# A change to a kernel

A Trainium2 kernel in Tile. Each change is traced through the code before it is run; then its result is given, and at the end why.

## The inputs

From the reference program:

~~~python
D_MODEL = 1024
BATCH = 1
SEQ = 256
DEPTH = 2
CTX_LEN = 256
GRID_W = 64
Q_BLOCK = 128
ROPE_THETA = 10000.0
NORM_EPS = 1e-6
HY_WIDTH = D_MODEL // 4
HY_SHORT = 3
HY_EMB = 33
HY_FILTER_HIDDEN = 64
HY_FAST_DECAY = 0.3
HY_SLOW_DECAY = 1.5
HY_DECAY_TARGET = 1e-2
DIFF_HEADS = 4
DIFF_WIDTH = D_MODEL // 4
DIFF_V_DIM = DIFF_WIDTH // DIFF_HEADS
DIFF_QK_DIM = DIFF_V_DIM // 2
GQA_HEAD_DIM = 64
GQA_WIDTH = D_MODEL // 2
GQA_HEADS = GQA_WIDTH // GQA_HEAD_DIM
GQA_KV_HEADS = GQA_HEADS // 4
GQA_REP = GQA_HEADS // GQA_KV_HEADS
MIX_WIDTH = HY_WIDTH + DIFF_WIDTH + GQA_WIDTH
OFF_DQ = 3 * HY_WIDTH
OFF_DK = OFF_DQ + 2 * DIFF_HEADS * DIFF_QK_DIM
OFF_DV = OFF_DK + 2 * DIFF_HEADS * DIFF_QK_DIM
OFF_GQ = OFF_DV + DIFF_WIDTH
OFF_GK = OFF_GQ + GQA_WIDTH
OFF_GV = OFF_GK + GQA_KV_HEADS * GQA_HEAD_DIM
IN_COLS = OFF_GV + GQA_KV_HEADS * GQA_HEAD_DIM
IN_SPLITS = [OFF_DQ, OFF_DK, OFF_DV, OFF_GQ, OFF_GK, OFF_GV]
D_FF = 256 * math.ceil(8 * D_MODEL / 3 / 256)
~~~

The reference program's inputs, by name, type and shape:

~~~text
x: float32 [1, 256, 1024]
c: float32 [1, 1024]
ctx: float32 [1, 256, 1024]
c_ctx: float32 [1024]
w_ada: float32 [2, 1024, 6144]
b_ada: float32 [2, 6144]
g_mix: float32 [2, 1024]
g_ffn: float32 [2, 1024]
w_in: float32 [2, 1024, 2304]
w_out: float32 [2, 1024, 1024]
hy_conv_w: float32 [2, 3, 768]
hy_conv_b: float32 [2, 768]
hy_w1: float32 [2, 33, 64]
hy_b1: float32 [2, 64]
hy_w2: float32 [2, 64, 64]
hy_b2: float32 [2, 64]
hy_w3: float32 [2, 64, 512]
hy_freq: float32 [2, 64]
hy_skip: float32 [2, 256]
diff_lq1: float32 [2, 32]
diff_lk1: float32 [2, 32]
diff_lq2: float32 [2, 32]
diff_lk2: float32 [2, 32]
diff_subln: float32 [2, 64]
gqa_qnorm: float32 [2, 64]
gqa_knorm: float32 [2, 64]
ffn_wg: float32 [1, 1024, 2816]
ffn_wu: float32 [1, 1024, 2816]
ffn_wd: float32 [1, 2816, 1024]
moe_router: float32 [1, 1024, 8]
moe_wg: float32 [1, 8, 1024, 3584]
moe_wu: float32 [1, 8, 1024, 3584]
moe_wd: float32 [1, 8, 3584, 1024]
g_final: float32 [1024]
~~~

## The kernel

This version passes the check below. Parts that the changes do not touch are left out, as marked.

~~~python
import math
from contextlib import ExitStack
import numpy as np
import concourse.bass as bass
import concourse.tile as tile
from concourse import mybir
from concourse._compat import with_exitstack
F32 = mybir.dt.float32
F32R = mybir.dt.float32r
I32 = mybir.dt.int32
AF = mybir.ActivationFunctionType
OP = mybir.AluOpType
AX = mybir.AxisListType
PSUM = bass.MemoryType.PSUM
D = 1024
KC = D // 128
SEQ = 256
DEPTH = 2
HY = 256
DFF = 2816
NE = 8
DFFE = 3584
EPS = 1e-6
DH, DQK, DV = 4, 32, 64
GH, GKV, GD = 8, 2, 64
OFF_DQ, OFF_DK, OFF_DV, OFF_GQ, OFF_GK = 768, 1024, 1280, 1536, 2048
R_CW, R_CB, R_SKIP, R_SUB, R_B1, R_B2, R_FREQ, R_GM, R_GF, R_BA = 0, 18, 24, 26, 27, 28, 29, 30, 38, 46
R_ALL = 94
MAGIC = 12582912.0
TWO_PI_HI = 6.28125
# ... lines 31 to 43 stand in the diff
    V, S, G, PE = nc.vector, nc.scalar, nc.gpsimd, nc.tensor
    def show(name, ap):
        if dbg is not None and name in dbg:
            nc.sync.dma_start(dbg[name], ap)
    def show4(name, aps):
        if dbg is not None and name in dbg:
            for t, ap in enumerate(aps):
                nc.sync.dma_start(dbg[name][:, t], ap)
    dr = ctx.enter_context(tc.tile_pool(name="spill", bufs=1, space=bass.MemoryType.DRAM))
    kq = ctx.enter_context(tc.tile_pool(name="keep", bufs=1))
    pa = ExitStack()
    kp = pa.enter_context(tc.tile_pool(name="consts", bufs=1))
    psum = pa.enter_context(tc.tile_pool(name="psum", bufs=2, space=PSUM))
    def bank(group, dt=F32):
        return psum.tile([128, 512], dt, name="ps" + group, tag=group, bufs=4 if group == "a" else 2)
    def run(g):
        for _ in g:
            pass
    def merge(*streams):
        done = [0] * len(streams)
        while True:
            left = [(done[j] / n, j) for j, (_, n) in enumerate(streams) if done[j] < n]
            if not left:
                break
            j = min(left)[1]
            next(streams[j][0], None)
            done[j] += 1
        for g, _ in streams:
# ... lines 72 to 75 left out
    def fr(ap):
        return ap.bitcast(F32)
# ... lines 78 to 84 left out
    identr = kq.tile([128, 128], F32R, name="identr")
    V.tensor_copy(identr, kc1[:, 0:128])
    nhalf = kq.tile([128, 16], F32, name="nhalf")
    V.memset(nhalf, -0.5)
    cst = kp.tile([128, KC, 32], F32, name="cst")
    V.memset(cst, 0.0)
    rT, gn, lam = [], [], []
    for i in range(DEPTH):
        rT.append(kp.tile([128, 128], F32, name=f"rT{i}"))
        ps = bank("t")
        PE.transpose(ps[:, 0:128], rows[:, i], ident)
# ... lines 96 to 100 left out
    def head_params():
        nc.sync.dma_start(vecs, I["p_vecs"].rearrange("(o l) c -> o l c", o=1).to_broadcast([128, 2, 256]))
        nc.sync.dma_start(rope, I["k_rope"].rearrange("(t p) c -> p t c", p=128))
        for i in range(DEPTH):
            V.tensor_scalar(vecs[:, i, 0:64], vecs[:, i, 0:64], -GD ** -0.5, None, op0=OP.mult)
            gn.append(vecs[:, i, 0:128].rearrange("p (a d) -> p a d", a=2))
            lam.append(kp.tile([128, 1], F32, name=f"lam{i}"))
# ... lines 108 to 116 left out
    def filters():
        with tc.tile_pool(name="flt", bufs=1) as fp:
# ... lines 119 to 132 left out
            for j in range(4):
# ... lines 134 to 136 left out
                S.activation(t[:, 0], raw, AF.Copy)
                G.tensor_sub(t[:, 1], raw, fr(t[:, 0]))
                dft.append(t)
                yield
            a = feat
            for w, r in ((w1.rearrange("k l n -> k (l n)"), R_B1), (w2, R_B2)):
                ps = bank("s")
                PE.matmul(ps[:, 0:256], w, a, start=True, stop=True)
                y = fp.tile([128, 256], F32, name="y", tag="hh")
                k = fp.tile([128, 256], F32, name="k", tag="hl")
# ... lines 147 to 149 left out
                G.tensor_scalar(k, k, MAGIC, None, op0=OP.subtract)
# ... lines 151 to 156 left out
            for i in range(DEPTH):
                o = slice(64 * i, 64 * i + 64)
                hd = []
                for t in range(2):
                    ps = bank("s")
                    PE.matmul(ps, a[o, 128 * t:128 * t + 128], w3[o], start=True, stop=True)
                    hd.append(fp.tile([128, 512], F32, name="hd", tag="hd", bufs=2))
                    V.tensor_mul(hd[t], ps, dec[:, t])
                    yield
                Hf[i] = dr.tile([128, 2, 2, 256], F32, name=f"hf{i}")
                for j in range(2):
# ... lines 168 to 173 left out
                    hh = fp.tile([128, 2, 256], F32R, name="hh", tag="hh")
                    hl = fp.tile([128, 2, 256], F32R, name="hl", tag="hl")
# ... lines 176 to 189 left out
    wp = pa.enter_context(tc.tile_pool(name="w", bufs=2))
    wk = pa.enter_context(tc.tile_pool(name="wk", bufs=2))
    up = pa.enter_context(tc.tile_pool(name="up", bufs=1))
# ... lines 193 to 196 left out
    def wload(src, a, b, raw=None):
        raw = wraw(src, a, b) if raw is None else raw
        hi = wp.tile([128, a, b], F32R, name="whi", tag="whi")
        lo = wp.tile([128, a, b], F32R, name="wlo", tag="wlo")
# ... lines 201 to 203 left out
    def rows_k(w, c0, n, k0=0, k1=KC):
        return w[128 * k0:128 * k1, c0:c0 + n].rearrange("(k p) n -> p k n", p=128)
    def mm3(ps, l, r, first, last):
        PE.matmul(ps, l[0], r[0], start=first, stop=False)
        PE.matmul(ps, l[0], r[1], start=False, stop=False)
        PE.matmul(ps, l[1], r[0], start=False, stop=last)
    held, ada_tag = {}, ["t"]
# ... lines 211 to 225 left out
    def ada_cols(i, v, r=None, *pool, hbs=(0, 1)):
        yield from ada_part(i, v, *pool, hbs=hbs)
        adp = held.pop((i, v)) if 1 in hbs else held[i, v]
        ps = bank("t")
        k0, k1 = 4 * hbs[0], 4 * hbs[-1] + 4
# ... lines 231 to 252 left out
    def ada_sum(i, v, n, then, *args):
        acc = [wk.tile([128, D], F32, name="acc", tag="aTl" if s else "aTh") for s in range(n)]
        for k in range(KC):
            for hb in range(2):
                sl = slice(512 * hb, 512 * hb + 512)
                raw = wk.tile([128, 512], F32, name="raw", tag="t2k", bufs=4)
                c0 = D * v + 512 * hb
# ... lines 260 to 269 left out
    def sum_cols(i, v, acc, ones, r=None):
        n = len(acc)
        ps = bank("t")
# ... lines 273 to 293 left out
    def load_x(s):
        xs = [wk.tile([128, D], F32, name="xn", tag="aTl" if s else "aTh") for _ in range(2)]
# ... lines 296 to 298 left out
    def normed(H, s, xs=None):
        ss = wk.tile([128, 2, 2], F32, name="ss", tag="ss", bufs=2)
        rs = wk.tile([128, 2], F32, name="rs", tag="rs", bufs=2)
        if xs is None:
            srcs = H[2 * s:2 * s + 2]
            xs = [wk.tile([128, D], F32, name="xn", tag="aTl" if s else "aTh") for _ in range(2)]
        else:
            srcs = xs
        for hb in range(2):
            for t in range(2):
                sq = wk.tile([128, 512], F32, name="sq", tag="e", bufs=5)
# ... lines 310 to 317 left out
        ps = bank("ts"[k2 % 2])
# ... lines 319 to 333 left out
        for s, xs in enumerate(xss):
            for k2 in range(KC // 2):
                modulate(s, turn_x(xs, k2), k2, col_a, col_b, uh, ul)
    def xblock(u, w, c0, n, tiles, take, pst=None, done=0):
# ... lines 338 to 340 left out
        for k0 in range(done, KC, kc):
            hi, lo = wload(rows_k(w, c0, n, k0, k0 + kc), kc, n)
# ... lines 343 to 365 left out
    def evac(dst, src):
        evac_n[0] += 1
        if evac_n[0] % 2:
            S.activation(dst, src, AF.Copy)
        else:
            V.tensor_copy(dst, src)
# ... lines 372 to 383 left out
        ps = bank("t")
        for c in range(nk):
            PE.transpose(ps[:, 128 * c:128 * c + 128], a[:, 128 * c:128 * c + 128], ident)
        at = half_of("aTh")
# ... lines 388 to 403 left out
    def mixer(i, u, streams, pools, begun, first, extra):
# ... lines 405 to 408 left out
        def take_dqk(t, ps):
# ... lines 410 to 424 left out
            for g in range(0 if isq else 2, 4):
# ... lines 426 to 428 left out
                dst = (qT if g < 2 else kT)[:, 4 * (g % 2):4 * (g % 2) + 4, 128 * t:128 * t + 128]
# ... lines 430 to 497 left out
        def head_norm(src, nh, t, j):
            sq = wk.tile([128, nh, GD], F32, name="hsq", tag="t2k", bufs=4)
            ss = wk.tile([128, nh], F32, name="hss", tag=f"hss{j}", bufs=2)
# ... lines 501 to 512 left out
        def take_gq(g):
            def take(t, ps):
                r = head_norm(ps[:, 0:256].rearrange("p (h d) -> p h d", d=GD), 4, t, 0)
                st = wk.tile([128, 4, 2, GD], F32R, name="gst", tag="e", bufs=5)
                S.activation(st[:, :, 0], r, AF.Copy)
                V.tensor_sub(st[:, :, 1], r, fr(st[:, :, 0]))
                sf = st.rearrange("p h a d -> p h (a d)")
                ps = bank("t", F32R)
                for m in range(4):
                    PE.transpose(ps[:, 128 * m:128 * m + 128], sf[:, m], identr)
                evac(qg[0][:, 4 * g:4 * g + 4, 128 * t:128 * t + 128], fr(ps).rearrange("p (m q) -> p m q", q=128))
# ... lines 524 to 552 left out
        def hy_blocks():
            for grp in (2, 1, 0):
                pst = [bank("a") for _ in range(2)]
                for k0 in (0, 4):
                    hi, lo = wload(rows_k(w, 256 * grp, 256, k0, k0 + 4), 4, 256)
# ... lines 558 to 577 left out
        qg.append(ap_.tile([128, GH, ntok], F32R, name="qg", tag="X1"))
# ... lines 579 to 649 left out
                    t = [wk.tile([128, streams, 256], F32, name="pt", tag="t2k", bufs=4) for _ in range(2)]
# ... lines 651 to 674 left out
        def diff_norm():
            on = wk.tile([128, 4, 256], F32, name="on", tag="st", bufs=1)
            for t in range(nq):
                p3 = od[:, t].rearrange("p (h d) -> p h d", d=64)
                sq = wk.tile([128, DH, 64], F32, name="dsq", tag="t2k", bufs=4)
                ss = wk.tile([128, DH], F32, name="dss", tag="dss", bufs=2)
# ... lines 681 to 702 left out
    def project(y, w, nq, gate, H):
        for hb in range(2):
            pst = [bank("a") for _ in range(nq)]
            order = (4, 6, 2, 0)
            for k0 in order:
                hi, lo = wload(rows_k(w, 512 * hb, 512, k0, k0 + 2), 2, 512)
# ... lines 709 to 722 left out
    def dense_ffn(u, gate, H, ap_):
        FT = DFF // 128
        half = FT // 2
        for fh in range(2):
            hh = ap_.tile([128, half, 512], F32R, name="hh", tag="hh")
            hl = ap_.tile([128, half, 512], F32R, name="hl", tag="hl")
            for f0 in range(0, half, 2):
                nf = min(2, half - f0)
                c0 = 128 * (fh * half + f0)
                kc = 1024 // (128 * nf)
                pst = [(bank("a"), bank("a")) for _ in range(nf)]
                for k0 in range(0, KC, kc):
                    ws = [wload(rows_k(I[n][0], c0, 128 * nf, k0, k0 + kc), kc, 128 * nf)
                          for n in ("ffn_wg", "ffn_wu")]
                    for j in range(nf):
                        cs = slice(128 * j, 128 * j + 128)
                        for ps, w in zip(pst[j], ws):
                            for k in range(kc):
                                mm3(ps, (w[0][:, k, cs], w[1][:, k, cs]), (u[0][:, k0 + k], u[1][:, k0 + k]),
                                    k0 + k == 0, k0 + k == KC - 1)
                        yield
                for j in range(nf):
                    pg, pu = pst[j]
                    sg = wk.tile([128, 512], F32, name="sg", tag="t2k", bufs=4)
                    S.activation(sg, pg, AF.Silu)
                    V.tensor_mul(sg, sg, pu)
                    S.activation(hh[:, f0 + j], sg, AF.Copy)
                    V.tensor_sub(hl[:, f0 + j], sg, fr(hh[:, f0 + j]))
            for hb in range(2):
                pst = [bank(g) for g in "stst"]
                for f0 in range(0, half, 2):
                    nf = min(2, half - f0)
                    r0 = 128 * (fh * half + f0)
                    hi, lo = wload(I["ffn_wd"][0][r0:r0 + 128 * nf, 512 * hb:512 * hb + 512]
                                   .rearrange("(k p) n -> p k n", p=128), nf, 512)
                    for t in range(4):
                        tk = slice(128 * t, 128 * t + 128)
                        for j in range(nf):
                            mm3(pst[t], (hh[:, f0 + j, tk], hl[:, f0 + j, tk]), (hi[:, j], lo[:, j]),
                                f0 + j == 0, f0 + j == half - 1)
                    yield
                for t in range(4):
                    residual(pst[t], t, hb, gate[t // 2], H)
    def new_u():
        uh = up.tile([128, KC, 512], F32R, name="uh", tag="uh")
        ul = up.tile([128, KC, 512], F32R, name="ul", tag="ul")
        return uh, ul
    def gates(i, v, n, pool):
        gts = [pool.tile([128, D], F32, name="gt", tag=f"gt{s}") for s in range(n)]
# ... lines 772 to 774 left out
    def begin():
        pst = {t: bank("a") for t in range(4)}
        def products(ts, ws):
            for t in ts:
                tk = slice(128 * t, 128 * t + 128)
                for k in range(4):
                    hi, lo = [x[:, k % 2] for x in ws[k // 2]]
                    mm3(pst[t], (u[0][:, k, tk], u[1][:, k, tk]), (hi, lo), k == 0, False)
        ET = mybir.EngineType
        with tc.tile_pool(name="start", bufs=1) as stp, tc.manual_schedule(
                engines={ET.PE, ET.Activation, ET.DVE, ET.SP}):
# ... lines 786 to 795 left out
            raws = [wraw(rows_k(I["w_in"][0], OFF_DQ, 512, k0, k0 + 2), 2, 512) for k0 in (0, 2)]
# ... lines 797 to 812 left out
    H = hp = None
    for i in range(DEPTH):
        last = i == DEPTH - 1
        n = 1 if last else 2
        u = new_u()
        if H is None:
            begun = begin()
        else:
            norm_T(cols[i, 1], cols[i, 0], *u, [normed(H, s) for s in range(2)])
        show(f"u{i}", fr(u[0]))
        with ExitStack() as mx:
            def pools(name):
                return mx.enter_context(tc.tile_pool(name=f"{name}{i}", bufs=1))
            y = mixer(i, u, n, pools, begun if i == 0 else None, ((filters(), 18),) if i == 0 else (),
                      () if last else ((ada_cols(i, 3), AP + 1),
                                       (chain(ada_cols(i, 4, R_GF), ada_part(i, 2)), 2 * AP + 1)))
        if H is None:
            hp = ctx.enter_context(tc.tile_pool(name="res", bufs=1, side="right"))
            H = []
            for j, nm in enumerate(("x", "ctx")):
                h = hp.tile([128, 2, D], F32, name="H", tag=f"H{j}")
                S.dma_start(h, I[nm].rearrange("o (t p) d -> p (o t) d", p=128))
                H += [h[:, 0], h[:, 1]]
        with tc.tile_pool(name=f"prj{i}", bufs=1) as gp:
            gt = [held.pop((i, 2))] if last else gates(i, 2, n, gp)
            run(project(y, I["w_out"][i], 2 * n, gt, H))
        show4(f"h{i}", H)
        if not last:
            u = new_u()
            norm_T(cols[i, 4], cols[i, 3], *u, [normed(H, s) for s in range(2)])
            with tc.tile_pool(name="ffn", bufs=1) as fp:
                gt = [fp.tile([128, D], F32, name="gt", tag=f"gt{s}") for s in range(n)]
                for v in (2, 5):
                    held[i + 1, v] = wk.tile([128, D], F32, name="adp", tag="adp", bufs=2)
                ones = fp.tile([128, 128], F32, name="ones")
                G.memset(ones, 1.0)
                merge((dense_ffn(u, gt, H, fp), 2 * (21 + 12)),
                      (chain(ada_sum(i, 5, 2, sum_rows, ones, gt),
                             ada_sum(i + 1, 0, 2, sum_cols, ones), ada_sum(i + 1, 1, 2, sum_cols, ones, R_GM),
                             ada_sum(i + 1, 3, 1, sum_cols, ones), ada_sum(i + 1, 4, 1, sum_cols, ones, R_GF),
                             ada_sum(i + 1, 2, 1, sum_rows, ones, [held[i + 1, 2]]),
                             ada_sum(i + 1, 5, 1, sum_rows, ones, [held[i + 1, 5]])), 7 * (2 * KC + 1)))
            show4("hffn", H)
    i = DEPTH - 1
# ... lines 857 to 862 stand in the diff
    gtf = mr.tile([128, D], F32, name="gtf")
    with tc.tile_pool(name="route", bufs=1) as rp:
        krow = rp.tile([128, 392], F32, name="krow")
        S.dma_start(krow, I["k_row"].to_broadcast([128, 392]))
        jlt = krow[:, 0:64].rearrange("p (e j) -> p e j", j=8)
        rr = krow[:, 64:128].rearrange("p (r e) -> p r e", e=8)
        ee = krow[:, 128:192].rearrange("p (r e) -> p r e", e=8)
        capr = krow[:, 192:200]
        slot = krow[:, 200:392]
        ones = rp.tile([128, 128], F32, name="ones")
# ... lines 873 to 875 left out
        rw = rp.tile([128, KC, NE], F32, name="rw")
        S.dma_start(rw, I["moe_router"][0].rearrange("(k p) e -> p k e", p=128))
        rws = rp.tile([128, KC, 2, NE], F32R, name="rws")
        V.tensor_copy(rws[:, :, 0], rw)
        V.tensor_sub(rws[:, :, 1], rw, fr(rws[:, :, 0]))
        ps = bank("t")
        for k in range(KC):
            for a in range(2):
                PE.matmul(ps[0:16, 0:256], rws[:, k].rearrange("p a e -> p (a e)"), u[a][:, k, 0:256],
                          start=(k == 0 and a == 0), stop=(k == KC - 1 and a == 1))
        lt = rp.tile([16, 256], F32, name="lt")
        V.tensor_copy(lt, ps[0:16, 0:256])
        ps = bank("t")
        for t in range(2):
            PE.transpose(ps[:, 16 * t:16 * t + 16], lt[:, 128 * t:128 * t + 128], ident[0:16, 0:16])
        lp = rp.tile([128, 2, 2, NE], F32, name="lp")
        V.tensor_copy(lp.rearrange("p t a e -> p (t a e)"), ps[:, 0:32])
        lg = rp.tile([128, 2, NE], F32, name="lg")
        V.tensor_add(lg, lp[:, :, 0], lp[:, :, 1])
        S.activation(gtf, held.pop((i, 5)), AF.Copy)
        utok = [mr.tile([128, 2, D], F32R, name="utok", tag="hA", bufs=2), hp.tile([128, 2, D], F32R, name="utok", tag="H1")]
        for a in range(2):
            for t in range(2):
                for kh in range(2):
                    ps = bank("s", F32R)
                    for k in range(4):
                        PE.transpose(ps[:, 128 * k:128 * k + 128], u[a][:, 4 * kh + k, 128 * t:128 * t + 128], identr)
                    S.activation(utok[a][:, t, 512 * kh:512 * kh + 512], fr(ps), AF.Copy)
        def place(val, n, name):
            sh = [128, n, NE, NE]
            a = val[:, :, None, :].to_broadcast(sh)
            b = val[:, :, :, None].to_broadcast(sh)
            gt1 = rp.tile(sh, F32, name=name + "_gt")
            eq1 = rp.tile(sh, F32, name=name + "_eq")
            pl = rp.tile([128, n, NE], F32, name=name + "_pl")
            V.tensor_tensor(gt1, a, b, op=OP.is_gt)
            V.tensor_tensor(eq1, a, b, op=OP.is_equal)
            V.tensor_mul(eq1, eq1, jlt[:, None].to_broadcast(sh))
# ... lines 914 to 916 left out
        mask = rp.tile([128, 2, NE], F32, name="mask")
        V.tensor_scalar(mask, place(lg, 2, "l"), 2.0, None, op0=OP.is_lt)
        lm = rp.tile([128, 2], F32, name="lm")
        V.reduce_max(lm, lg, axis=AX.X)
        ge = rp.tile([128, 2, NE], F32, name="ge")
        V.tensor_sub(ge, lg, lm[:, :, None].to_broadcast([128, 2, NE]))
# ... lines 923 to 925 left out
        V.reduce_sum(gs, ge, axis=AX.X)
        V.reciprocal(gs, gs)
        gates_e = mr.tile([128, 2, NE], F32, name="gates_e")
        V.tensor_mul(gates_e, ge, gs[:, :, None].to_broadcast([128, 2, NE]))
        pc = bank("t")
        PE.matmul(pc[:, 0:8], ones, mask[:, 0], start=True, stop=False)
        PE.matmul(pc[:, 0:8], ones, mask[:, 1], start=False, stop=True)
        PE.matmul(pc[:, 8:16], tri, mask[:, 0], start=True, stop=True)
        PE.matmul(pc[:, 16:24], ones, mask[:, 0], start=True, stop=False)
        PE.matmul(pc[:, 16:24], tri, mask[:, 1], start=False, stop=True)
        cnt = rp.tile([128, 1, NE], F32, name="cnt")
        V.tensor_copy(cnt[:, 0], pc[:, 0:8])
        pos = rp.tile([128, 2, NE], F32, name="pos")
        V.scalar_tensor_tensor(pos, mask, -1000.0, pc[:, 8:24].rearrange("p (t e) -> p t e", e=8), op0=OP.mult,
                               op1=OP.add)
        perm = rp.tile([128, NE, NE], F32, name="perm")
        V.tensor_tensor(perm, place(cnt, 1, "c")[:, 0, None, :].to_broadcast([128, NE, NE]), rr, op=OP.is_equal)
        def permuted(val, n, dst):
            sh = [128, n, NE, NE]
            tmp = rp.tile(sh, F32, name="ptmp", bufs=2)
            V.tensor_mul(tmp, val[:, :, None, :].to_broadcast(sh), perm[:, None].to_broadcast(sh))
            V.reduce_sum(dst, tmp, axis=AX.X)
        cs = rp.tile([128, 1, NE], F32, name="cs")
        permuted(cnt, 1, cs)
        ov = rp.tile([128, NE], F32, name="ov")
        V.tensor_tensor(ov, cs[:, 0], capr, op=OP.is_gt)
        ctl = rp.tile([128, 9], F32, name="ctl")
        V.reduce_sum(ctl[:, 8:9], ov, axis=AX.X)
        et = rp.tile([128, NE, NE], F32, name="et")
        V.tensor_mul(et, perm, ee)
        V.reduce_sum(ctl[:, 0:8], et, axis=AX.X)
        ctli = mr.tile([128, 9], I32, name="ctli")
        V.tensor_copy(ctli, ctl)
        posr = rp.tile([128, 2, NE], F32, name="posr")
# ... lines 960 to 966 stand in the diff
                V.tensor_scalar(pick[:, t, c0:c0 + w], slot[:, b:b + w], posr[:, t, r:r + 1], None, op0=OP.is_equal)
    show("um", fr(utok[0]))
    show("gates", gates_e)
    pa.close()
    ids = {}
    def ex(r):
        if r not in ids:
            v = nc.values_load(ctli[0:1, r:r + 1], engines=[mybir.EngineType.SP], min_val=0, max_val=NE - 1)
            ids[r] = bass.ds(v, 1)
        return ids[r]
    pm = ctx.enter_context(ExitStack())
    rawp = pm.enter_context(tc.tile_pool(name="raws", bufs=RAW))
# ... lines 979 to 993 stand in the diff
    def mload(src, a, b):
        return split_w(load_raw(src, a, b), a, b)
    def wblock(w, e, r0, nr, c0, ncol):
        src = w[0][e, r0:r0 + nr, c0:c0 + ncol]
        return src.rearrange("o (k p) n -> p (o k) n", p=128)
# ... lines 999 to 1007 stand in the diff
    def drive(rounds):
        flat = [(n, s) for n, rnd in enumerate(rounds) for s in rnd]
        raws, tiles, ahead = {}, {}, [0, 0]
        def load(upto):
            while ahead[0] < min(upto, len(flat)):
                raws[ahead[0]] = load_raw(flat[ahead[0]][1][1](), *flat[ahead[0]][1][2])
                ahead[0] += 1
        def split(rnd):
            while ahead[1] < len(flat) and flat[ahead[1]][0] <= rnd:
                s = flat[ahead[1]][1]
                load(ahead[1] + 1)
                raw = raws.pop(ahead[1])
                tiles[ahead[1]] = (raw,) + (split_w(raw, *s[2]) if s[3] else ())
                ahead[1] += 1
        load(RAW)
        first_tokens()
        split(0)
        n = 0
        with tc.manual_schedule(engines={mybir.EngineType.PE}):
            for r, rnd in enumerate(rounds):
                split(r + 1)
                for i, s in enumerate(rnd):
                    if s[3]:
                        s[3](tiles[n + i])
                for i, s in enumerate(rnd):
                    if s[4]:
                        s[4](tiles[n + i])
                    tiles.pop(n + i)
                n += len(rnd)
                load(n + RAW)
                for fn, args in due.pop(now[0], []):
                    fn(*args)
                now[0] += 1
                if r == len(rounds) - 3:
                    fin.append(Final())
            while due:
# ... lines 1044 to 1102 stand in the diff
                        cs = slice(512 * h, 512 * h + 512)
# ... lines 1104 to 1129 stand in the diff
            if j == 0:
# ... lines 1131 to 1161 stand in the diff
                    src = hB[r, fb][:, c:c + 2]
                    S.activation(s[:, 0], src, AF.Copy)
# ... lines 1164 to 1222 stand in the diff
        g = gates_r[:, t, r:r + 1]
        if not fin:
            V.scalar_tensor_tensor(sl, o, g, sl, op0=OP.mult, op1=OP.add)
        else:
            with tc.issue_after(newest[0].ins):
# ... lines 1228 to 1244 stand in the diff
                V.tensor_add(o, o, part)
            S.activation(self.sq, o, AF.Square, accum_out=self.ss[:, t, hb:hb + 1])
            (V if hb else G).tensor_mul(o, o, self.gf[:, 512 * hb:512 * hb + 512])
            if hb == 1:
                o, ss = self.o[t], self.ss[:, t]
                V.tensor_add(ss[:, 2:3], ss[:, 0:1], ss[:, 1:2])
                V.tensor_scalar(ss[:, 2:3], ss[:, 2:3], 1.0 / D, EPS, op0=OP.mult, op1=OP.add)
                G.tensor_tensor(ss[:, 2:3], ss[:, 2:3], nhalf[:, 0:1], op=OP.pow)
                if t == 0:
                    V.tensor_scalar(o, o, ss[:, 2:3], None, op0=OP.mult)
                else:
# ... lines 1256 to 1271 stand in the diff
                nc.sync.dma_start(raw, ud[a][:, 4 * kh:4 * kh + 4])
# ... lines 1273 to 1283 stand in the diff
                        wt = mload(wblock(w, es, 512 * kh, 512, 256 * fb, 256), 4, 256)
                        for j in range(2):
                            cs_ = slice(128 * j, 128 * j + 128)
                            for k in range(4):
                                kk = 4 * kh + k
                                mm3(ps[j], (wt[0][:, k, cs_], wt[1][:, k, cs_]), (uT[0][:, kk], uT[1][:, kk]),
                                    kk == 0, kk == KC - 1)
                    for j in range(2):
                        sj = sg[:, 256 * j:256 * j + 256]
                        if a == 0:
                            S.activation(sj, ps[j], AF.Silu)
                        else:
                            V.tensor_mul(sj, sj, ps[j])
                            S.activation(hh[:, j], sj, AF.Copy)
                            V.tensor_sub(hl[:, j], sj, fr(hh[:, j]))
                for j in range(2):
                    wd = mload(wblock(WD, es, 256 * fb + 128 * j, 128, 0, D), 1, D)
                    for t in range(2):
                        tk = slice(128 * t, 128 * t + 128)
                        for hb in range(2):
                            hs = slice(512 * hb, 512 * hb + 512)
                            mm3(d[t][hb], (hh[:, j, tk], hl[:, j, tk]), (wd[0][:, 0, hs], wd[1][:, 0, hs]),
                                fb == 0 and j == 0, fb == DFFE // 256 - 1 and j == 1)
            for t in range(2):
                for hb in range(2):
                    sl = acc[0][:, t, 512 * hb:512 * hb + 512]
# ... lines 1310 to 1314 left out
def constants():
# ... lines 1316 to 1326 left out
    for hd in (DQK, GD):
        m = hd // 4
# ... lines 1329 to 1346 left out
    e, j = np.meshgrid(np.arange(NE), np.arange(NE), indexing="ij")
    k["k_row"] = np.concatenate([(j < e).ravel(), e.ravel(), j.ravel(), CAPS,
# ... lines 1349 to 1351 left out
def packed(a):
    rows = np.zeros((DEPTH, 128, 128), np.float32)
    for r, n in ((R_CW, "hy_conv_w"), (R_CB, "hy_conv_b"), (R_SKIP, "hy_skip"), (R_GM, "g_mix"), (R_GF, "g_ffn"),
                 (R_BA, "b_ada")):
        v = np.asarray(a[n]).reshape(DEPTH, -1, 128)
        rows[:, r:r + v.shape[1]] = v
# ... lines 1358 to 1367 left out
def kernel(**inputs):
# ... lines 1369 to 1371 left out
    arrays, I = {}, {}
# ... lines 1373 to 1375 left out
    for n, a in data.items():
        arrays[f"in_{n}_dram"] = a
        I[n] = nc.dram_tensor(f"in_{n}_dram", a.shape, mybir.dt.from_np(a.dtype), kind="ExternalInput").ap()
    out = nc.dram_tensor("out_0_dram", (1, SEQ, D), F32, kind="ExternalOutput").ap()
# ... lines 1380 to 1383 left out
~~~

## The check

Each version is built for the chip and then run in the instruction-level simulator with its race detector on. The run must end, and the outputs must be finite and agree with the reference within bounds. A version can fail by a data race, a semaphore race, a deadlock, NaN or inf, wrong values, a read of memory that it has not written, or a refusal by the build. The simulator fills memory that was never written with NaN and refuses most reads of bytes that still belong to an earlier tile. Tile gives a tile its slot at its first write; tiles of one tag take their slots in the order in which the code first writes them, while other ready work may be reordered; a deadlock over slots is found when the kernel is built.

## Change 1, to the kernel above

~~~diff
--- before.py
+++ after.py
@@ -31,13 +31,13 @@
 TWO_PI_MID = float(np.float32(2 * math.pi - 6.28125))
 TWO_PI_LO = float(np.float32(2 * math.pi - 6.28125 - np.float64(np.float32(2 * math.pi - 6.28125))))
 PI_SAFE = 3.1415925
-CAPS = [192, 160, 128, 128, 64, 64, 64, 32]
-COLS = [(0, 0, 0, "B"), (128, 1, 0, "B"), (256, 2, 0, "B"), (384, 3, 0, "B"), (512, 0, 128, "A"), (576, 4, 0, "A"),
-        (640, 5, 0, "A"), (704, 6, 0, "A"), (768, 1, 128, "C"), (800, 7, 0, "C")]
+CAPS = [192, 160, 96, 96, 64, 64, 64, 32]
+COLS = [(0, 0, 0, "B"), (128, 1, 0, "B"), (256, 0, 128, "A"), (320, 4, 0, "A"), (384, 5, 0, "A"), (448, 6, 0, "A"),
+        (512, 1, 128, "C"), (544, 2, 0, "C"), (576, 2, 32, "C"), (608, 2, 64, "C"), (640, 3, 0, "C"), (672, 3, 32, "C"),
+        (704, 3, 64, "C"), (736, 7, 0, "C")]
 WIDE = {"B": 128, "A": 64, "C": 32}
-RAW = 11
+RAW = 14
 UPS = [(0, 1024), (1024, 1024), (2048, 1024), (3072, 512)]
-COST = {"B": 1.39, "A": 0.87, "C": 0.44}
 @with_exitstack
 def trunk(ctx: ExitStack, tc: tile.TileContext, I, out, dbg=None):
     nc = tc.nc
@@ -857,6 +857,9 @@
     u = new_u()
     norm_T(cols[i, 4], cols[i, 3], *u, [normed(H, 0)])
     ud = [dr.tile([128, KC, 256], F32, name=f"ud{a}") for a in range(2)]
+    hd = dr.tile([128, 2, D], F32, name="hd")
+    for t in range(2):
+        S.dma_start(hd[:, t], H[t])
     for a in range(2):
         S.dma_start(ud[a], fr(u[a][:, :, 0:256]))
     mr = ctx.enter_context(tc.tile_pool(name="moer", bufs=1, side="right"))
@@ -960,7 +963,7 @@
         permuted(pos, 2, posr)
         gates_r = mr.tile([128, 2, NE], F32, name="gates_r")
         permuted(gates_e, 2, gates_r)
-        pick = mr.tile([128, 2, 832], F32R, name="pick")
+        pick = mr.tile([128, 2, 768], F32R, name="pick")
         for c0, r, b, kind in COLS:
             w = WIDE[kind]
             for t in range(2):
@@ -979,15 +982,15 @@
     mp = pm.enter_context(tc.tile_pool(name="moe", bufs=1))
     mps = pm.enter_context(tc.tile_pool(name="mps", bufs=4, space=PSUM))
     def mbank(tag, dt=F32):
-        return mps.tile([128, 512], dt, name="m" + tag, tag=tag, bufs={"b": 5, "a": 2, "q": 1}[tag])
+        return mps.tile([128, 512], dt, name="m" + tag, tag=tag, bufs={"b": 3, "a": 3, "q": 2}[tag])
     def load_raw(src, a, b):
         raw = rawp.tile([128, a, b], F32, name="raw", tag="raw")
         nc.sync.dma_start(raw, src)
         return raw
     newest = [None]
     def split_w(raw, a, b):
-        hi = mp.tile([128, a, b], F32R, name="whi", tag="whi", bufs=4)
-        lo = mp.tile([128, a, b], F32R, name="wlo", tag="wlo", bufs=4)
+        hi = mp.tile([128, a, b], F32R, name="whi", tag="whi", bufs=3)
+        lo = mp.tile([128, a, b], F32R, name="wlo", tag="wlo", bufs=3)
         S.activation(hi, raw, AF.Copy)
         newest[0] = V.tensor_sub(lo, raw, fr(hi))
         return hi, lo
@@ -999,9 +1002,14 @@
     WG, WU, WD = I["moe_wg"], I["moe_wu"], I["moe_wd"]
     NF = DFFE // 128
     xs, acc = {}, []
-    colof = {(kind, r): c0 for c0, r, _, kind in COLS}
-    parts = {r: [k for k in "BAC" if (k, r) in colof] for r in range(NE)}
-    hB, hA, half = {}, {}, {}
+    units = {r: [] for r in range(NE)}
+    for c0, r, _, kind in COLS:
+        u = units[r]
+        if kind == "C" and u and u[-1][0] == "C" and len(u[-1]) == 2:
+            u[-1] += (c0,)
+        else:
+            u.append((kind, c0))
+    hB, hF, half = {}, {}, {}
     now, due = [0], {}
     def after(n, fn, *args):
         due.setdefault(now[0] + n, []).append((fn, args))
@@ -1044,59 +1052,59 @@
                 now[0] = min(due)
                 for fn, args in due.pop(now[0]):
                     fn(*args)
-    def beside(main, others):
-        mean = (sum(s[0] for s in main) + sum(s[0] for s in others)) / (len(main) + len(others))
-        out, owed, j = [], 0.0, 0
-        for n in range(0, len(main), 2):
-            rnd = main[n:n + 2]
-            owed += sum(s[0] - mean for s in rnd)
-            left = len(main) - 60 - n
-            while j < len(others) and (owed >= 0 or len(others) - j > 2 * left):
-                owed -= mean - others[j][0]
-                rnd.append(others[j])
-                j += 1
-            out.append(rnd)
+    def beside(main, others, tail):
+        out, j, n = [], 0, len(main) // 2
+        for i in range(n):
+            upto = (i + 1) * (len(others) - tail) // n
+            out.append(main[2 * i:2 * i + 2] + others[j:upto])
+            j = upto
+        while j < len(others):
+            out.append(others[j:j + 4])
+            j += 4
         return out
-    def gather(tiles):
-        c0 = colof[tiles[0]]
-        whole = tiles[0][0] != "B"
-        n = sum(WIDE[t[0]] for t in tiles)
-        for t in tiles:
-            w = WIDE[t[0]]
-            xs[t] = mp.tile([128, KC, w], F32, name="xA", tag="x" + t[0], bufs={"A": 4, "C": 2}[t[0]]) if whole else mp.tile(
-                [128, KC, 2, w], F32R, name="xB", tag="xB", bufs=4)
+    def weave(*streams):
+        out, done = [], [0] * len(streams)
+        total = [sum(map(len, g)) * (1 if i else 0.8) for i, g in enumerate(streams)]
+        while any(streams):
+            j = min((done[j] / total[j], j) for j in range(len(streams)) if streams[j])[1]
+            g = streams[j].pop(0)
+            done[j] += len(g)
+            out += g
+        return out
+    def gather(c0, n, dst):
         for k in range(KC):
             ps = mbank("b")
             for a in range(2):
-                o = ps[:, 0:n] if whole else ps[:, n * a:n * a + n]
+                o = ps[:, n * a:n * a + n] if len(dst) > 1 else ps[:, 0:n]
                 for t in range(2):
                     PE.matmul(o, utok[a][:, t, 128 * k:128 * k + 128], pick[:, t, c0:c0 + n],
-                              start=(t == 0 and not (whole and a)), stop=(t == 1 and not (whole and not a)))
-            for t in tiles:
-                w, j = WIDE[t[0]], colof[t] - c0
-                if whole:
-                    evac(xs[t][:, k], ps[:, j:j + w])
-                else:
-                    evac(xs[t][:, k], ps.rearrange("p (a s) -> p a s", a=2)[:, :, j:j + w])
-    def mm_few(o, n, x, w, first, last):
-        s = x.shape[1]
-        for h in range(128 // s):
-            PE.matmul(o[s * h:s * h + s, 0:n], x, w[:, n * h:n * h + n], start=first, stop=last,
-                      tile_position=(0, s * h), skip_group_check=True)
+                              start=(t == 0 and (len(dst) > 1 or a == 0)), stop=(t == 1 and (len(dst) > 1 or a == 1)))
+            if len(dst) > 1:
+                for j, x in enumerate(dst):
+                    evac(x[:, k], ps.rearrange("p (a s) -> p a s", a=2)[:, :, 128 * j:128 * j + 128])
+            else:
+                evac(dst[0][:, k], ps[:, 0:n])
+    def mm_few(o, n, xs_, w, first, last):
+        for j, x in enumerate(xs_):
+            s = x.shape[1]
+            for h in range(128 // s):
+                PE.matmul(o[s * h:s * h + s, n * j:n * j + n], x, w[:, n * h:n * h + n], start=first, stop=last,
+                          tile_position=(0, s * h), skip_group_check=True)
     def products(r, dense, few, load, shape):
-        fns = [fn if any(k in parts[r] for k in ks) else None for fn, ks in ((dense, "B"), (few, "AC"))]
-        return sum(COST[k] for k in parts[r]), load, shape, *fns
+        fns = [fn if any((u[0] == "B") == (fn is dense) for u in units[r]) else None for fn in (dense, few)]
+        return r, load, shape, *fns
     def up(r, fb):
         bk = {}
         c0, width = UPS[fb]
         kn = 1024 // width
-        ring = "b" if "B" in parts[r] else "a"
+        ring = "b" if units[r][0][0] == "B" else "a"
         def step(j, k0):
             first, last = k0 == 0, k0 + kn == KC
             def dense(wt):
+                u = units[r][0]
                 if first:
-                    bk["B"] = [mbank(ring) for _ in range(width // 512)]
-                x, o = xs["B", r], bk["B"]
+                    bk[u] = [mbank(ring) for _ in range(width // 512)]
+                x, o = xs[u], bk[u]
                 for i in range(kn):
                     k = k0 + i
                     for h, oh in enumerate(o):
@@ -1104,26 +1112,27 @@
                         mm3(oh, (x[:, k, 0], x[:, k, 1]), (wt[1][:, i, cs], wt[2][:, i, cs]), first and i == 0,
                             last and i == kn - 1)
                 if last:
-                    after(0, activate, "B", r, fb, j, o)
+                    activate(u, r, fb, j, o)
             def few(wt):
-                kind = parts[r][-1]
-                if first:
-                    bk[kind] = [mbank(ring)]
-                x, o = xs[kind, r], bk[kind]
-                for i in range(kn):
-                    mm_few(o[0], width * WIDE[kind] // 128, x[:, k0 + i], wt[0][:, i], first and i == 0,
-                           last and i == kn - 1)
-                if last:
-                    after(0, activate, kind, r, fb, j, o)
+                for u in units[r]:
+                    if u[0] != "B":
+                        if first:
+                            bk[u] = [mbank(ring)]
+                        for i in range(kn):
+                            mm_few(bk[u][0], width * WIDE[u[0]] // 128, [x[:, k0 + i] for x in xs[u]], wt[0][:, i],
+                                   first and i == 0, last and i == kn - 1)
+                        if last:
+                            activate(u, r, fb, j, bk[u])
             return products(r, dense, few, lambda: wblock((WG, WU)[j], ex(r), 128 * k0, 128 * kn, c0, width),
                             (kn, width))
-        return [step(j, k0) for j in range(2) for k0 in range(0, KC, kn)]
-    def activate(kind, r, fb, j, o):
-        w = UPS[fb][1] * WIDE[kind] // 128
+        return [[step(j, k0) for j in range(2) for k0 in range(0, KC, kn)]]
+    def activate(u, r, fb, j, o):
+        w = UPS[fb][1] * WIDE[u[0]] // 128 * (len(u) - 1)
         if j == 0:
-            half[kind, r] = mp.tile([128, 1024], F32, name="sgB", tag="big", bufs=3) if kind == "B" else mp.tile(
-                [128, 512], F32, name="sgA", tag="sgA", bufs=2)
-        sg = half[kind, r]
+            n = 8 * WIDE[u[0]] * (len(u) - 1)
+            half[u] = mp.tile([128, n], F32, name="sg", tag={1024: "big", 512: "sgA", 256: "sgC"}[n],
+                              bufs=2 if n == 1024 else 3)
+        sg = half[u]
         for h, oh in enumerate(o):
             n = min(512, w - 512 * h)
             s = sg[:, 512 * h:512 * h + n]
@@ -1131,31 +1140,36 @@
                 S.activation(s, oh[:, 0:n], AF.Silu)
             else:
                 V.tensor_mul(s, s, oh[:, 0:n])
-                after(1 + h, turn, kind, r, fb, h, s)
-    def turn(kind, r, fb, h, s):
+                after(1 + h, turn, u, r, fb, h, s)
+    def turn(u, r, fb, h, s):
         q = mbank("q")
         n = s.shape[1] // 128
         for c in range(n):
             PE.transpose(q[:, 128 * c:128 * c + 128], s[:, 128 * c:128 * c + 128], ident)
-        f0, g = UPS[fb][0] // 128, 128 // WIDE[kind]
-        q4 = q[:, 0:128 * n].rearrange("p (c s) -> p c s", s=128)
-        if kind == "B":
-            if h == 0:
-                hB[r, fb] = mp.tile([128, 8, 128], F32, name="hB", tag="hB", bufs=4)
-            evac(hB[r, fb][:, 4 * h:4 * h + n], q4)
-        else:
-            if fb == 0:
-                hA[r] = mr.tile([128, NF, WIDE[kind]], F32, name="hA", tag="hA", bufs=2)
-            evac(hA[r][:, f0:f0 + g * n].rearrange("p (a c) s -> p c a s", a=g),
-                 q4.rearrange("p c (a s) -> p c a s", a=g))
+        w, m = WIDE[u[0]], len(u) - 1
+        f0, g, n = UPS[fb][0] // 128, 128 // w, n // m
+        for j in range(m):
+            q4 = q[:, 128 * n * j:128 * n * j + 128 * n].rearrange("p (c s) -> p c s", s=128)
+            if u[0] == "B":
+                if h == 0:
+                    hB[r, fb] = mp.tile([128, UPS[fb][1] // 128, 128], F32, name="hB", tag="hB" if fb < 3 else "hB3",
+                                        bufs=3 if fb < 3 else 1)
+                evac(hB[r, fb][:, 4 * h:4 * h + n], q4)
+            else:
+                if fb == 0 and j == 0:
+                    hF[u] = mr.tile([128, NF, m, w], F32, name="hF", tag="hA" if m * w == 64 else "hC",
+                                    bufs=2 if m * w == 64 else 3)
+                evac(hF[u][:, f0:f0 + g * n, j].rearrange("p (a c) s -> p c a s", a=g),
+                     q4.rearrange("p c (a s) -> p c a s", a=g))
     def down(r):
         o, cut = {}, {}
-        ring = "b" if "B" in parts[r] else "a"
+        ring = "b" if units[r][0][0] == "B" else "a"
         def step(f):
             first, last = f == 0, f == NF - 1
             def dense(wt):
+                u = units[r][0]
                 if first:
-                    o["B"] = [mbank(ring) for _ in range(2)]
+                    o[u] = [mbank(ring) for _ in range(2)]
                 fb, c = divmod(f, 8)
                 if f % 2 == 0:
                     s = mp.tile([128, 2, 2, 128], F32R, name="stB", tag="stB", bufs=2)
@@ -1164,59 +1178,69 @@
                     V.tensor_sub(s[:, 1], src, fr(s[:, 0]))
                     cut[0] = s
                 s = cut[0]
-                for h, oh in enumerate(o["B"]):
+                for h, oh in enumerate(o[u]):
                     cs = slice(512 * h, 512 * h + 512)
                     mm3(oh, (s[:, 0, f % 2], s[:, 1, f % 2]), (wt[1][:, 0, cs], wt[2][:, 0, cs]), first, last)
-                if last and parts[r] == ["B"]:
-                    after(0, finish, r, o)
+                if last:
+                    take(u, o[u])
             def few(wt):
-                kind = parts[r][-1]
-                if first:
-                    o[kind] = [mbank(ring)]
-                mm_few(o[kind][0], 8 * WIDE[kind], hA[r][:, f], wt[0][:, 0], first, last)
+                for u in units[r]:
+                    if u[0] != "B":
+                        if first:
+                            o[u] = [mbank(ring)]
+                        mm_few(o[u][0], 8 * WIDE[u[0]], [hF[u][:, f, j] for j in range(len(u) - 1)], wt[0][:, 0],
+                               first, last)
+                        if last:
+                            take(u, o[u])
                 if last:
-                    after(0, finish, r, o)
+                    after(0, finish, r)
             return products(r, dense, few, lambda: wblock(WD, ex(r), 128 * f, 128, 0, D), (1, D))
-        return [step(f) for f in range(NF)]
-    def finish(r, o):
-        ys, pt = {}, {}
-        for kind in parts[r]:
-            ys[kind] = []
-            for ob in o[kind]:
-                n = min(512, 8 * WIDE[kind])
-                y = mp.tile([128, 2, 512], F32R, name="y" + kind, tag="big", bufs=3)[:, :, 0:n]
-                S.activation(y[:, 0], ob[:, 0:n], AF.Copy)
-                V.tensor_sub(y[:, 1], ob[:, 0:n], fr(y[:, 0]))
-                ys[kind].append(y)
-            c0, w = colof[kind, r], WIDE[kind]
-            if kind == "B":
-                pds = [pick[:, t, c0:c0 + 128] for t in range(2)]
-            else:
-                g = 128 // w
-                pd = mp.tile([128, 2, g, w], F32R, name="pd", tag="pt")
-                G.tensor_copy(pd, fr(pick[:, :, None, c0:c0 + w]).to_broadcast([128, 2, g, w]))
-                pds = [pd[:, t].rearrange("p a s -> p (a s)") for t in range(2)]
-            q = mbank("q", F32R)
-            for t in range(2):
-                PE.transpose(q[:, 128 * t:128 * t + 128], pds[t], identr)
-            p = mp.tile([128, 2, 128], F32R, name="pt" + kind, tag="pt" + kind)
-            evac(p, fr(q[:, 0:256]).rearrange("p (t s) -> p t s", s=128))
-            pt[kind] = p
-        n = 256 if "C" in parts[r] else 512
+        return [[step(f) for f in range(NF)]]
+    ys = {}
+    def take(u, o):
+        ys[u] = []
+        n = min(512, 8 * WIDE[u[0]] * (len(u) - 1))
+        for ob in o:
+            tag = "big" if u[0] == "B" else "yA" if n == 512 else "yC"
+            y = mp.tile([128, 2, n], F32R, name="y" + u[0], tag=tag, bufs=1 if tag == "yA" else 2)
+            S.activation(y[:, 0], ob[:, 0:n], AF.Copy)
+            V.tensor_sub(y[:, 1], ob[:, 0:n], fr(y[:, 0]))
+            ys[u].append(y)
+    def finish(r):
+        pt = {}
+        for u in units[r]:
+            w = WIDE[u[0]]
+            for j, c0 in enumerate(u[1:]):
+                if u[0] == "B":
+                    pds = [pick[:, t, c0:c0 + 128] for t in range(2)]
+                else:
+                    g = 128 // w
+                    pd = mp.tile([128, 2, g, w], F32R, name="pd", tag="pt")
+                    G.tensor_copy(pd, fr(pick[:, :, None, c0:c0 + w]).to_broadcast([128, 2, g, w]))
+                    pds = [pd[:, t].rearrange("p a s -> p (a s)") for t in range(2)]
+                q = mbank("q", F32R)
+                for t in range(2):
+                    PE.transpose(q[:, 128 * t:128 * t + 128], pds[t], identr)
+                p = mp.tile([128, 2, 128], F32R, name="pt" + u[0], tag="ptF", bufs=6)
+                evac(p, fr(q[:, 0:256]).rearrange("p (t s) -> p t s", s=128))
+                pt[u, j] = p
+        n = 256 if any(u[0] == "C" for u in units[r]) else 512
         for j, (c0, t) in enumerate((c0, t) for c0 in range(0, D, n) for t in range(2)):
-            after(1 + j, scatter, r, t, c0, n, ys, pt)
+            after(1 + j * n // 512, scatter, r, t, c0, n, pt)
     fin = []
-    def scatter(r, t, c0, n, ys, pt):
+    def scatter(r, t, c0, n, pt):
         o = mbank("q")[:, 0:n]
         ops = []
-        for kind in parts[r]:
-            w = WIDE[kind]
-            for a in range(2):
-                if kind == "B":
-                    ops.append((pt[kind][:, t], ys[kind][c0 // 512][:, a, c0 % 512:c0 % 512 + n]))
-                else:
-                    q, i = divmod(c0, 8 * w)
-                    ops.append((pt[kind][w * q:w * q + w, t], ys[kind][0][w * q:w * q + w, a, i:i + n]))
+        for u in units[r]:
+            w = WIDE[u[0]]
+            for j in range(len(u) - 1):
+                for a in range(2):
+                    if u[0] == "B":
+                        ops.append((pt[u, j][:, t], ys[u][c0 // 512][:, a, c0 % 512:c0 % 512 + n]))
+                    else:
+                        q, i = divmod(c0, 8 * w)
+                        i += 8 * w * j
+                        ops.append((pt[u, j][w * q:w * q + w, t], ys[u][0][w * q:w * q + w, a, i:i + n]))
         for j, (l, m) in enumerate(ops):
             PE.matmul(o, l, m, start=(j == 0), stop=(j == len(ops) - 1))
         sl = acc[0][:, t, c0:c0 + n]
@@ -1228,17 +1252,21 @@
                 V.scalar_tensor_tensor(sl, o, g, gtf[:, c0:c0 + n], op0=OP.mult, op1=OP.mult)
                 fin[0].add(t, c0 // 512, sl)
     def whole(r):
-        return [s for fb in range(len(UPS)) for s in up(r, fb)] + down(r)
+        return [g for fb in range(len(UPS)) for g in up(r, fb)] + down(r)
+    def flat(groups):
+        return [s for g in groups for s in g]
     class Final:
         def __init__(self):
-            self.gf = mp.tile([128, D], F32, name="gf", tag="xB", bufs=4)
+            self.gf = mp.tile([128, D], F32, name="gf", tag="xB")
             nc.sync.dma_start(self.gf, I["g_final"].rearrange("(o d) -> o d", o=1).to_broadcast([128, D]))
-            self.o = [mp.tile([128, D], F32, name="fo", tag="xB", bufs=4) for _ in range(2)]
-            self.sq = mp.tile([128, 512], F32, name="fsq", tag="sgA", bufs=2)
+            fo = hp.tile([128, 2, D], F32, name="fo", tag="H0")
+            nc.sync.dma_start(fo, hd)
+            self.o = [fo[:, t] for t in range(2)]
+            self.sq = mp.tile([128, 512], F32, name="fsq", tag="sgA", bufs=3)
             self.ss = mp.tile([128, 2, 3], F32, name="fss", tag="pt")
             for t in range(2):
-                G.tensor_mul(self.o[t], acc[0][:, t], gtf)
-                G.tensor_add(self.o[t], self.o[t], H[t])
+                G.tensor_mul(acc[0][:, t], acc[0][:, t], gtf)
+                G.tensor_add(self.o[t], self.o[t], acc[0][:, t])
         def add(self, t, hb, part=None):
             o = self.o[t][:, 512 * hb:512 * hb + 512]
             if part is not None:
@@ -1256,16 +1284,23 @@
                     S.activation(o, o, AF.Copy, scale=ss[:, 2:3])
                 nc.sync.dma_start(out[0, 128 * t:128 * t + 128], o)
     def first_tokens():
-        gather([("B", 0), ("B", 1)])
-        gather([k for k in colof if k[0] != "B"])
-        gather([("B", 2), ("B", 3)])
+        xB = [mp.tile([128, KC, 2, 128], F32R, name="xB", tag="xB"),
+              hp.tile([128, KC, 2, 128], F32R, name="xB", tag="H0")]
+        gather(0, 256, xB)
+        xF = mp.tile([128, KC, 512], F32, name="xF", tag="xF")
+        gather(256, 512, [xF])
+        for r in range(NE):
+            for u in units[r]:
+                w = WIDE[u[0]]
+                xs[u] = xB[u[1] // 128] if u[0] == "B" else [xF[:, :, c0 - 256:c0 - 256 + w] for c0 in u[1:]]
         acc.append(hp.tile([128, 2, D], F32, name="acc", tag="H1"))
         G.memset(acc[0], 0.0)
-    drive(beside([s for r in range(4) for s in whole(r)], [s for r in range(4, 8) for s in whole(r)]))
+    drive(beside(flat(whole(1) + whole(0)), weave(whole(7), whole(2) + whole(3)) + flat(whole(4) + whole(5) + whole(6)),
+                 8))
     flag = nc.values_load(ctli[0:1, 8:9], min_val=0, max_val=NE)
     with tc.If(flag > 0):
         G.memset(acc[0], 0.0)
-        uT = [mp.tile([128, KC, 256], F32R, name=f"uT{a}", tag="xB", bufs=4) for a in range(2)]
+        uT = [mp.tile([128, KC, 256], F32R, name=f"uT{a}", tag=("xB", "xF")[a]) for a in range(2)]
         for a in range(2):
             for kh in range(2):
                 raw = rawp.tile([128, 4, 256], F32, name="raw", tag="raw")
@@ -1273,11 +1308,11 @@
                 S.activation(uT[a][:, 4 * kh:4 * kh + 4], raw, AF.Copy)
         for e in range(NE):
             es = slice(e, e + 1)
-            d = [[mbank("b") for _ in range(2)] for _ in range(2)]
+            d = [[mbank("b"), mbank("ba"[t])] for t in range(2)]
             for fb in range(DFFE // 256):
-                hh = mp.tile([128, 2, 256], F32R, name="hh", tag="big", bufs=3)
-                hl = mp.tile([128, 2, 256], F32R, name="hl", tag="big", bufs=3)
-                sg = mp.tile([128, 512], F32, name="sgf", tag="sgA", bufs=2)
+                hh = mp.tile([128, 2, 256], F32R, name="hh", tag="big", bufs=2)
+                hl = mp.tile([128, 2, 256], F32R, name="hl", tag="big", bufs=2)
+                sg = mp.tile([128, 512], F32, name="sgf", tag="sgA", bufs=3)
                 for a, w in enumerate((WG, WU)):
                     ps = [mbank("a")[:, 0:256] for _ in range(2)]
                     for kh in range(2):
~~~

### Trace

**Step 1. The hunks in order.**
- CAPS, COLS, RAW: ranks 2 and 3 become three 32-wide "C" pieces, the column space is 768, and there are 14 raw slots.
- `hd`: a DRAM copy of `H[0:2]`. `pick` is 768 wide.
- `mbank`: b 3, a 3, q 2. `whi` and `wlo` have 3 slots.
- `units`: tuples `(kind, c0, ...)` replace `colof` and `parts`.
- `beside`, `weave`, `gather`, `mm_few`, `products`, `up`: new round order, two x pieces per matmul group, and `activate` called at once.
- `activate`, `turn`, `down`, `take`, `finish`, `scatter`: tags `sgC`, `hB3`, `hC`, `yA` (1 slot), `yC` (2), `ptF` (6).
- `Final`: `fo` in H0, refilled from `hd`; `gf` in xB.
- `first_tokens`, the `drive` call and the fallback: xB, xF, H0, and `d` on three b banks and one a bank.

**Step 2. COLS and units.** Rank 0 gives `("B",0)` and `("A",256)`. Rank 1 gives `("B",128)` and `("C",512)`. Rank 2 gives `("C",544,576)` and `("C",608)`. Rank 3 gives `("C",640,672)` and `("C",704)`. Ranks 4, 5, 6 give A at 320, 384, 448. Rank 7 gives `("C",736)`. Slot offsets reach 128+64 = 192, the width of `slot`; the last column is 736+32 = 768, the width of `pick`. The loop rebinds the outer `u`, but the later closures set a local `u` and the fallback reads `ud`, so nothing stale is read.

**Step 3. PSUM.** 3+3+2 = 8 banks. `up(0,0)` takes two b banks for B and one for A, three in all. The fallback `d` takes b, b, b, a, leaving two a banks for `ps`. The count closes.

**Step 4. H0.** Is H0 overwritten before its old value is saved? `S.dma_start(hd[:, t], H[t])` reads H0 before `xB[1]` is first written there, and a slot is released only after all its accessors. Both tiles are 8192 bytes. `fo` follows the last read of `("B",128)`, in `up(1)`, long past. Closed by the slot release.

**Step 5. SBUF.** mp: xB 8192, xF 16384, whi and wlo 24576, stB 4096, big 8192, sgA 6144, sgC 3072, hB 12288, hB3 2048, yA 4096, yC 4096, pt 1024, ptF 6144: 100352. Raw adds 57344. mr: gtf 4096, hA 16384, hC 10752, pick 6144, 192 small: 37568. hp 16384. The sum is 211648 against about 212,800, leaving about 1,200 for `keep`, where `identr` takes 512 and `nhalf` 64. The other `keep` tiles stand in lines left out, so the total cannot be formed; a refusal for space stays possible but unshown.

**Step 6. Rounds.** `up` has 16+16+16+8 = 56 steps and `down` 28, so a rank has 84. `main` has 168 steps, ranks 1 then 0, in 84 rounds. `others` has 504. With `tail` 8, `upto = (i+1)*496//84`, so round 83 reaches 496, and then two rounds of 4 follow: rounds 84 and 85, 86 in all. A round holds about 8 steps, and `split(r + 1)` may ask for raw 15 with 14 slots. Its load then waits for raws 0 and 1 of round r, whose PE readers need only tiles already loaded. That is a delay, not a cycle.

**Step 7. The end of rank 0.** Main step 167 is f = 27 of rank 0, in round 83. `few` calls `take` for A, and `after(0, finish, r)` runs `finish(0)` at 83. There is no C, so n = 512 and j = 0..3 give `scatter` at 84, 85, 86, 87.

**Step 8. The end of rank 6.** Its last step is `others` index 503, in round 85. `take` runs there, `finish(6)` runs at 85, and its scatters come at 86, 87, 88, 89.

**Step 9. `yA`.** Do two live `yA` tiles meet? For A, `n = min(512, 8*64*1)` = 512, so the tag is `yA` with `bufs=1` for rank 0 and for rank 6. Rank 0's tile is read by all four scatters: for c0 = 512, `q, i = divmod(512, 512)` gives rows 64 to 127 of `ys[u][0]`. Its last reader is therefore the j = 3 scatter at 87. Rank 6's `yA` is first written by `S.activation(y[:, 0], ob[:, 0:n], AF.Copy)` from round 85, which needs that slot free.

The PE order, from `due` lists filled in order of appending, is at 86: rank 0 j = 2, then rank 6 j = 0; at 87: rank 0 j = 3, then rank 6 j = 1. The `while due:` loop stands inside `tc.manual_schedule(engines={mybir.EngineType.PE})`, so PE keeps the code's order.

Rank 6's j = 0 matmul needs its `yA` data. That write needs rank 0's tile released. The release needs rank 0's j = 3 matmul, and that stands behind rank 6's j = 0 matmul on PE. The cycle closes with no outside exit. The Trainium skill's page on TensorE says matmuls start and complete in program order, so the chip would not break it either.

**Step 10. `Final`.** Who adds after it? It is appended at `r == len(rounds) - 3` = 83, after the due calls of 83. Rank 0's four scatters (84 to 87) and rank 6's four (86 to 89) all find `fin` non-empty. `add` runs twice for each (t, hb), multiplying by `gf`, normalising and storing twice; rank 6's part lands on already scaled rows. Even without the cycle, the values would be wrong.

**Step 11. Other places, briefly.** `yC` has 2 slots for ranks 3, 1 and 7 around rounds 39 to 46. Rank 1 finishes at 41 and rank 7 at 42. Rank 3 ends when about 235 of `others` are done, near round 39, so its last scatter at 43 was queued ahead of rank 7's first at 43. That is tight, and one round later it would be a second cycle; the exact weave is not run here. `ptF` holds 3+2+1 = 6 there, which fits. In `mm_few`, PSUM rows start at `s*h`, a multiple of 32 or 64, matching `tile_position`.

**Step 12. Weighing.** The slot cycle on `yA` holds on every schedule that keeps PE in code order, and it would be met when the kernel is built, before any value is computed. The double `add` would give wrong values only if the build got past it. Space is unproved. The forecast is a deadlock over the `yA` slot, with wrong values as the next candidate.

Verdict before the run: it deadlocks (chance of passing: 4 in 100).

### Result

The version deadlocked.

~~~text
DeadlockException: Deadlock detected!
Tile yA_16263 (needed by I-16264, InstActivation from kernel.py::1206) is waiting for a slot of tag 'yA' (without tag= or offset=, a tile's tag is its name) of pool 'moe' (bufs=1); all of that tag's slots are held by yA_16197.
Tile pd_16275 (needed by I-16276, InstTensorCopy from kernel.py::1219) is waiting for a slot of tag 'pt' of pool 'moe' (bufs=1); all of that tag's slots are held by fss_16233.
If the tiles on a line above must be live at the same time, raise bufs= for their tag or give some of them another tag.
  line 1415, in kernel: with tile.TileContext(nc) as tc:
~~~

## Trying a fix

Step 9 found the fault: `yA_16263` is rank 6's, `yA_16197` rank 0's. The `pd_16275` line is rank 6's `pd` behind `fss_16233`, written early through step 10's `add`. Rank 0 must scatter before `Final`: a longer `tail`. Separately, `mm_few`'s second piece restarts a shared bank.

~~~diff
--- before.py
+++ after.py
@@ -1089,5 +1089,5 @@
             s = x.shape[1]
             for h in range(128 // s):
-                PE.matmul(o[s * h:s * h + s, n * j:n * j + n], x, w[:, n * h:n * h + n], start=first, stop=last,
+                PE.matmul(o[s * h:s * h + s, n * j:n * j + n], x, w[:, n * h:n * h + n], start=first and j == 0, stop=last,
                           tile_position=(0, s * h), skip_group_check=True)
     def products(r, dense, few, load, shape):
@@ -1297,5 +1297,5 @@
         G.memset(acc[0], 0.0)
     drive(beside(flat(whole(1) + whole(0)), weave(whole(7), whole(2) + whole(3)) + flat(whole(4) + whole(5) + whole(6)),
-                 8))
+                 24))
     flag = nc.values_load(ctli[0:1, 8:9], min_val=0, max_val=NE)
     with tc.If(flag > 0):
~~~

Tail 24 gives 90 rounds: rank 0 scatters at 84 to 87, `Final` follows at 87, and rank 6 scatters at 90 to 93, with `pd` written before `fss`. The weave's ends move to 39 and 44, so two `yC` slots still suffice. In `mm_few`, a second start in one bank and quadrant would clear the first piece's bits and lose its k = 0 product; now it overwrites clear bits. Left-out fallback lines remain a risk. Chance of passing: 77 in 100.

The patched version passed the check.

The pass confirms that the deadlock over both slots is gone. It does not single out `start=first and j == 0`, which no run tested alone, and the patched version was not run on a chip. The patch cures the deadlock and keeps the change; it gives up 16 `others` steps beside `main`, run in four more rounds. `fss` still shares the one "pt" slot, safe only while the last `pd` is written before it; a tag of its own would remove that dependence, if the space allows it.

## Why change 1 failed

The deciding rule: a slot is held until the last use of its tile, and a tag's tiles take slots in code order, so the build deadlocks when all of the tag's slots are held and the last use of each tile holding them itself waits for the next tile. For `yA` the wait runs through the code's order on PE, as step 9 says. For "pt" it runs through the data: `fss`, first written in rank 0's `add`, stays held until the last `add` of rank 6, which waits for `pd`. In the kernel before the change, rank 3 was last and B-only: `finish` made no `pd` after `fss`, and the A and C ranks had finished rounds earlier.

The trace in hindsight. Step 9 decided it. The `pt` cycle was missed: step 10 put `Final` in round 83 but did not look at the tag of `fss`.

Step 11 is false in "Rank 1 finishes at 41 and rank 7 at 42" and in rank 3 "near round 39". Running `weave` with tail 8, rank 7 ends at the 224th of `others`, round 37, and rank 3 at the 252nd, round 42; rank 1 at 41 is right. So its feared second `yC` cycle does not arise: rank 7's scatters end in 41.

Step 5 rested on left-out `keep` tiles; the patched version builds with the same tiles, so the space suffices. The wrong values of step 10's double `add` were never computed, because the build stopped first. The patched version lacks it: `Final` comes in round 87, after that round's due calls, rank 0's last scatter among them. Step 11 checked only the rows in `mm_few` and missed its `start=first`: for a unit of two pieces the second piece's start clears the written-bits of the whole bank in that quadrant, as the Trainium skill's page on PSUM states, so the first piece's next matmul overwrites its partial sum. The patched version's `start=first and j == 0` removes this separate fault, which the deadlock would have hidden.

To carry over. When a change lets two ranks finish a few rounds apart, for each tag that may run out of slots write down the round of the last use of the oldest tile and of the first write of the next, and include tiles of other helpers, such as `fss`, that borrow the tag. A last use that comes later in the code is only a delay unless it waits, in whatever way (here through data or through an engine's fixed order), for the new tile; then, if no other slot of the tag can come free, it is a deadlock.
